# A change to a kernel

A Trainium2 kernel in Tile. Each change is traced through the code before it is run; then its result is given, and at the end why.

## The inputs

From the reference program:

~~~python
D_MODEL = 1024
BATCH = 1
SEQ = 2048
DEPTH = 2
DEC_BATCH = 8
DEC_SEQ = 4
PAST_LEN = 16384
PAGE_SIZE = 128
N_MIXERS = 2
N_ATTN_LAYERS = (DEPTH + 1) // 2
N_LRU_LAYERS = DEPTH // 2
N_HEADS = 8
N_KV_HEADS = 2
HEAD_DIM = D_MODEL // N_HEADS
ATTN_WIDTH = N_HEADS * HEAD_DIM
KV_WIDTH = N_KV_HEADS * HEAD_DIM
N_IDX_HEADS = 16
IDX_DIM = 64
TOPK_MAX = 256
ROPE_THETA = 500000.0
ROT_FRAC = 4
Q_BLOCK = 128
ATTN_SPLITS = (ATTN_WIDTH, KV_WIDTH, KV_WIDTH, N_IDX_HEADS * IDX_DIM, IDX_DIM, N_IDX_HEADS, ATTN_WIDTH)
IN_A = sum(ATTN_SPLITS)
LRU_WIDTH = D_MODEL
N_LRU_BLOCKS = 4
LRU_BLOCK = LRU_WIDTH // N_LRU_BLOCKS
CONV_W = 4
LRU_C = 8.0
EPS = 1e-6
POOL_SLACK = 1.25
kernel_name = "hybrid_dsa_rglru_adaln_step"
F32 = jnp.float32
~~~

The reference program's inputs, by name, type and shape:

~~~text
x_prompt: float32 [1, 2048, 1024]
x_sample: float32 [8, 4, 1024]
cache_k: float32 [1, 1280, 128, 2, 128]
cache_v: float32 [1, 1280, 128, 2, 128]
cache_idx_k: float32 [1, 1280, 128, 64]
state_conv: float32 [1, 8, 3, 1024]
state_h: float32 [1, 8, 1024]
page_table: int32 [8, 128]
c_prompt: float32 [1, 1024]
c_sample: float32 [8, 1024]
norm_g: float32 [2, 1024]
ada_w: float32 [2, 1024, 3072]
ada_b: float32 [2, 3072]
attn_w_in: float32 [1, 1024, 3664]
attn_q_norm: float32 [1, 128]
attn_k_norm: float32 [1, 128]
attn_w_out: float32 [1, 1024, 1024]
lru_w_in: float32 [1, 1024, 2048]
lru_conv_w: float32 [1, 4, 1024]
lru_conv_b: float32 [1, 1024]
lru_w_a: float32 [1, 4, 256, 256]
lru_b_a: float32 [1, 1024]
lru_w_x: float32 [1, 4, 256, 256]
lru_b_x: float32 [1, 1024]
lru_lam: float32 [1, 1024]
lru_w_out: float32 [1, 1024, 1024]
~~~

## The kernel

This version passes the check below. Parts that the changes do not touch are left out, as marked.

~~~python
import math
from contextlib import ExitStack
import numpy as np
import concourse.bass as bass
import concourse.tile as tile
from concourse import mybir
from concourse._compat import with_exitstack
F32 = mybir.dt.float32
F32R = mybir.dt.float32r
BF16 = mybir.dt.bfloat16
I32 = mybir.dt.int32
U32 = mybir.dt.uint32
# ... lines 13 to 15 left out
PSUM = bass.MemoryType.PSUM
DRAM = bass.MemoryType.DRAM
P = 128
D = 1024
S = 2048
NT = S // P
KT = D // P
H = 8
HD = 128
IH = 16
ID = 64
NB = 8
TD = 4
RS = NB * TD
# ... lines 30 to 33 left out
NEG = -1.0e30
# ... lines 35 to 47 left out
def _inv_cdf(p):
    lo, hi = -12.0, 12.0
    for _ in range(200):
# ... lines 51 to 56 left out
def _constants():
    c = {}
    r = np.arange(P)
    c["ident"] = np.eye(P, dtype=np.float32)
    c["causal"] = np.where(r[None, :] <= r[:, None], 0.0, NEG).astype(np.float32)
    z = np.zeros((P, NT), np.float32)
    cf = np.zeros((P, NT), np.float32)
    for t in range(2 * P, S):
# ... lines 65 to 74 left out
    c["s_nm"] = np.where((r[:, None] < 4) & (j4[None, :] < r[:, None]), NEG, 0.0).astype(np.float32)
# ... lines 76 to 89 left out
    for order in (
        ["ident", "causal", "tk_z", "tk_c", "tk_h", "iota9"],
# ... lines 92 to 100 left out
_ROPE_P = np.ascontiguousarray(
    _rope_table(np.arange(S)).reshape(NT, P, 64).transpose(1, 0, 2).reshape(P, NT * 64)
)
_ROPE_S = np.ascontiguousarray(np.tile(_rope_table(PAST + np.arange(TD)), (NB, 1)))
# ... lines 105 to 111 left out
def rope(k, eng, z, nh, d, tab, tmp_pool, rows=P):
# ... lines 113 to 115 left out
    t1 = tmp_pool.tile([P, nh, r], F32, tag=f"rp1_{nh * r}", name="rp1")[:rows]
    t2 = tmp_pool.tile([P, nh, r], F32, tag=f"rp2_{nh * r}", name="rp2")[:rows]
# ... lines 118 to 135 left out
def rstd(k, pool, ss, n, rows, cols, tag):
    ms = pool.tile([P, cols], F32, tag=f"ms_{tag}", name="ms")[:rows]
    rs = pool.tile([P, cols], F32, tag=f"rs_{tag}", name="rs")[:rows]
    k.nc.vector.tensor_scalar(ms, ss, 1.0 / n, EPS, ALU.mult, ALU.add)
    k.nc.gpsimd.tensor_tensor(rs, ms, k.mhalf[:rows, :cols], ALU.pow)
# ... lines 141 to 146 left out
def setup(k, ctx, tc):
# ... lines 148 to 159 left out
    nc.vector.tensor_copy(k.ident_r, k.ident)
# ... lines 161 to 169 left out
def cond_t(k, pool, pps):
# ... lines 171 to 174 left out
    nc.scalar.activation(c, c, AF.Silu, bias=0.0, scale=1.0)
    ps = pps.tile([P, 512], F32, tag="z", name="cps")
    for j in range(KT):
        nc.tensor.transpose(ps[:, j * 16 : j * 16 + 9], c[:, j * P : (j + 1) * P], k.ident[:9, :9])
# ... lines 179 to 182 left out
def ada(k, li, pool, wpool, pps):
# ... lines 184 to 186 left out
    for part, name in ((1, "s"), (0, "b"), (2, "gate")):
        for half in range(2):
# ... lines 189 to 196 left out
            rows = pool.tile([41, 512], F32, tag="mrow", name="mrow")
            nc.vector.tensor_tensor(rows, ps[:41, :], ab, ALU.add)
            if name == "s":
                g = pool.tile([41, 512], F32, tag="grow", name="grow")
                nc.scalar.dma_start(g, dram_ap(k.a["norm_g"], li * D + n0, [[0, 41], [1, 512]]))
                nc.vector.scalar_tensor_tensor(rows, rows, k.one9[:41], g, ALU.add, ALU.mult)
            sl = slice(n0, n0 + 512)
            pb = pps.tile([P, 512], F32, tag="z", name="bps")
            nc.tensor.matmul(pb[:RS], k.s_e9[:41, :], rows, start=True, stop=True)
# ... lines 206 to 209 left out
            nc.tensor.matmul(pb[:1], k.sel0[:41, 0:1], rows, start=True, stop=True)
# ... lines 211 to 213 left out
def make_h(k, x, s, b, pool, pps, tpool, eng):
# ... lines 215 to 217 left out
    nc.scalar.activation(h, x, AF.Square, bias=0.0, scale=1.0, accum_out=ss)
# ... lines 219 to 223 left out
    for c in range(2):
        ps = pps.tile([P, 4, P], F32, tag="tr", name="htr")
        for j in range(4):
            nc.tensor.transpose(ps[:, j, :], h[:, (4 * c + j) * P : (4 * c + j + 1) * P], k.ident)
        split_ps(k, hi[:, 4 * c : 4 * c + 4, :], lo[:, 4 * c : 4 * c + 4, :], ps)
    return hi, lo
def load_w(k, src, row_stride, c0, w, wpool, engs, base=0):
    nc = k.nc
    out = []
    for kk in range(0, KT, 2):
# ... lines 234 to 239 left out
        out.append((hi, lo))
# ... lines 241 to 244 left out
    mm(ps, ah, bh, start=start, stop=False)
    mm(ps, ah, bl, start=False, stop=False)
    mm(ps, al, bh, start=False, stop=stop)
def evac_in(k, gi, i, ps, pool, eng):
# ... lines 249 to 251 left out
    rows = slice(i * P, (i + 1) * P)
    if gi == 0:
# ... lines 254 to 257 left out
        nc.scalar.activation(aw, w, AF.Abs, bias=0.0, scale=1.0 / 32.0)
        sg = k.sg_all[:, i, :]
        nc.vector.tensor_scalar(sg, w, 0.0, 2.0, ALU.is_ge, ALU.mult)
        nc.vector.tensor_scalar(sg, sg, -1.0, None, ALU.add)
        rope(k, eng, z, 1, ID, tab, pool)
        nc.sync.dma_start(k.o["ik_prompt"][rows, :], z[:, 0, :])
        off, n = G0 - a, b - G0
    elif gi in (1, 2):
# ... lines 266 to 272 left out
    elif gi in (3, 4, 5):
# ... lines 274 to 276 left out
        if gi == 3:
            nc.scalar.dma_start(k.o["v_prompt"][rows, :], z[:, 2:4, :].rearrange("p h d -> p (h d)"))
        sq = pool.tile([P, nh, HD], F32, tag="sq", name="sq", bufs=1)
        nc.scalar.activation(sq, z[:, :nh, :], AF.Square, bias=0.0, scale=1.0)
# ... lines 281 to 287 left out
        if gi == 3:
            nc.sync.dma_start(k.o["k_prompt"][rows, :], z[:, :nh, :].rearrange("p h d -> p (h d)"))
# ... lines 290 to 295 left out
    nc.scalar.activation(g[:, :n], ps[:, off : off + n], AF.Silu, bias=0.0, scale=1.0)
    c0 = a + off - G0
    nc.scalar.dma_start(k.g_d[i][:, c0 : c0 + n], g[:, :n])
def sample_h(k, li, x, pool, pps, tag):
    nc = k.nc
    ss = pool.tile([P, 2], F32, tag="sh_ss", name="sh_ss")
    for half in range(2):
        junk = pool.tile([P, 512], F32, tag="u", name="junk")
        nc.scalar.activation(junk[:RS], x[half], AF.Square, bias=0.0, scale=1.0, accum_out=ss[:RS, half : half + 1])
# ... lines 305 to 314 left out
    ps = pps.tile([P, KT, RS], F32, tag="tr", name="shps")
    for j in range(KT):
        nc.tensor.transpose(ps[:, j, :], x[j // 4][:, j % 4 * P : (j % 4 + 1) * P], k.ident[:RS, :RS])
# ... lines 318 to 325 left out
    ps = pst[:RS, :]
# ... lines 327 to 329 left out
    with k.tc.high_priority(offset=AHEAD):
        sample_evac(k, gi, ps, pool)
def sample_evac(k, gi, ps, pool):
# ... lines 333 to 341 left out
    elif gi in (1, 2):
# ... lines 343 to 346 left out
    elif gi in (3, 4, 5):
# ... lines 348 to 353 left out
        nc.scalar.activation(sq, z[:, :nh, :], AF.Square, bias=0.0, scale=1.0)
# ... lines 355 to 371 left out
    nc.scalar.activation(g[:, :n], ps[:, off : off + n], AF.Silu, bias=0.0, scale=1.0)
    c0 = a + off - G0
    nc.sync.dma_start(k.sg_d[:, c0 : c0 + n], g[:, :n])
def sample_scores(k, pool, pps):
    nc = k.nc
    V = nc.vector
# ... lines 378 to 381 left out
    ps = pps.tile([P, 512], F32, tag="st", name="ptps")
    nc.tensor.transpose(ps[:, 0:8], ptf, k.ident[:8, :8])
    V.tensor_copy(k.pages, ps[:, 0:8])
    idx = pool.tile([P, 8, NB], I32, tag="s_idx", name="s_idx", bufs=1)
# ... lines 386 to 391 left out
    for o in range(2):
        for m in range(8):
            c0 = (2 * m + o) * ID
            nc.tensor.transpose(qps[:, o, m, :], qf[:, c0 : c0 + 2 * ID], k.ident[:RS, :RS])
    bd = pool.tile([P, NB, 2, TD, IH], F32, tag="bd", name="bd", bufs=1)
    V.memset(bd, 0.0)
    for par in range(2):
        pr = slice(par * 64, par * 64 + 64)
# ... lines 400 to 408 left out
    V.tensor_tensor(
        wm, k.s_w.unsqueeze(1).to_broadcast([RS, RS, IH]), k.ident[:RS, :RS].unsqueeze(2).to_broadcast([RS, RS, IH]), ALU.mult
    )
    ps = pps.tile([P, 512], F32, tag="st", name="s_wps")
    nc.tensor.matmul(ps, k.ones128[:RS], wm.rearrange("p r h -> p (r h)"), start=True, stop=True)
    wb = pool.tile([P, NB, TD * IH], F32, tag="s_wb", name="s_wb", bufs=1)
    V.tensor_copy(wb.rearrange("p b c -> p (b c)"), ps)
    ps = pps.tile([P, 512], F32, tag="st", name="s_kps")
    nc.tensor.transpose(ps[:ID, 0:RS], k.s_ki[:, 0, :], k.ident[:RS, :RS])
    kn = pool.tile([ID, RS], F32, tag="s_kn", name="s_kn", bufs=1)
    V.tensor_copy(kn, ps[:ID, 0:RS])
    ps = pps.tile([P, 512], F32, tag="sd", name="s_nps")
    for b in range(NB):
# ... lines 422 to 429 left out
    V.tensor_tensor(sn3, sn3, k.s_nm[:TD].unsqueeze(1).to_broadcast([TD, NB, TD]), ALU.add)
    rows = bass.AP(tensor=k.a["cache_idx_k"].tensor, offset=0, ap=[[1024, 1280 * 8], [1, 1024]])
    for b in range(NB):
        for e in range(8):
            raw = pool.tile([P, 1024], F32, tag="s_raw", name="s_raw")
            nc.gpsimd.indirect_dma_start(
                out=raw, out_offset=None, in_=rows, in_offset=bass.IndirectOffsetOnAxis(ap=idx[:, e, b : b + 1], axis=0)
            )
            for g in range(2):
                tp = pps.tile([P, 4, P], F32, tag="st", name="s_tp")
                for j in range(4):
                    nc.tensor.transpose(tp[:, j, :], raw[:, (g * 4 + j) * P : (g * 4 + j + 1) * P], k.ident)
# ... lines 442 to 455 left out
def sample_threshold(k, pool, pps):
    nc = k.nc
    V = nc.vector
    u, cand, m, f, keep = (pool.tile([P, RS], I32, tag=f"st_{x}", name=f"st_{x}", bufs=1) for x in "ucmfk")
    cnt = pool.tile([P, RS], F32, tag="st_cnt", name="st_cnt", bufs=1)
    cn = pool.tile([TD, RS], F32, tag="st_cn", name="st_cn", bufs=1)
    junk = pool.tile([P, P], BF16, tag="st_junk", name="st_junk", bufs=1)
# ... lines 463 to 470 left out
    def total(op, ps):
        V.tensor_tensor(cn, k.SN, fT[:TD], op)
        V.tensor_tensor(cnt[:TD], cnt[:TD], cn, ALU.add)
        nc.tensor.matmul(ps[:, 0:RS], k.ones128, cnt, start=True, stop=True)
        return ps[:, 0:RS]
    def count(op, ps):
        for r in range(RS):
            V.tensor_scalar(junk, k.SC[:, r, :], fT[:, r : r + 1], None, op, ALU.add, accum_out=cnt[:, r : r + 1])
        return total(op, ps)
    def count_top(op, ps):
        V.tensor_tensor(ge, C, fT.unsqueeze(2).to_broadcast([P, RS, 16]), op)
        V.tensor_reduce(cnt, ge, AX.X, ALU.add)
        return total(op, ps)
    def bisect(counter, ps):
        V.memset(u, 0)
        for bit in range(31, -1, -1):
            V.tensor_scalar(cand, u, top if bit == 31 else 1 << bit, None, ALU.bitwise_or)
            to_float(cand)
            V.tensor_scalar(keep, counter(ALU.is_ge, ps), TOPK - 0.5, None, ALU.is_ge)
# ... lines 490 to 494 left out
    ps = pps.tile([P, 512], F32, tag="sd", name="st_ps")
# ... lines 496 to 498 left out
    for hf in range(2):
        V.tensor_tensor(full[:, hf, :], C[:, :, hf * 8 + 7], fT, ALU.is_ge)
# ... lines 501 to 511 left out
    V.tensor_scalar(k.s_need, count(ALU.is_gt, ps4), -1.0, float(TOPK), ALU.mult, ALU.add)
def sample_select(k, pool, pps):
    nc = k.nc
    V = nc.vector
    def t32(name, n=1, dt=F32):
        return pool.tile([P, RS * n], dt, tag=f"ss_{name}", name=f"ss_{name}", bufs=1)
    thr, need = k.sT, k.s_need
    mnew = pool.tile([TD, RS, TD], F32, tag="ss_mnew", name="ss_mnew", bufs=1)
    V.tensor_tensor(
        mnew, k.SN.unsqueeze(2).to_broadcast([TD, RS, TD]), k.ident[:TD, :TD].unsqueeze(1).to_broadcast([TD, RS, TD]), ALU.mult
    )
    new = t32("new", 4)
    ps = pps.tile([P, 512], F32, tag="st", name="ss_nps")
# ... lines 525 to 528 left out
    fl = pool.tile([P, NB], I32, tag="ss_fl", name="ss_fl", bufs=1)
    pc, ph = (pool.tile([P, NB], F32, tag=f"ss_p{x}", name=f"ss_p{x}", bufs=1) for x in "ch")
# ... lines 531 to 536 left out
    for j, x in ((P, ph), (P + 1, pc)):
        V.tensor_copy(R[:, :, j].rearrange("p (b t) -> p b t", t=TD), x.unsqueeze(2).to_broadcast([P, NB, TD]))
# ... lines 539 to 542 left out
    for q in range(4):
        rr = slice(q * HR, (q + 1) * HR)
# ... lines 545 to 547 left out
        V.tensor_tensor(gt, x, bc, ALU.is_gt)
# ... lines 549 to 559 left out
        V.tensor_tensor(rank, rank, need[:, rr].unsqueeze(2).to_broadcast([P, HR, P]), ALU.is_le)
# ... lines 561 to 572 left out
    V.tensor_tensor(ngt3, new3, thr.unsqueeze(2).to_broadcast([P, RS, TD]), ALU.is_gt)
    V.tensor_tensor(neq3, new3, thr.unsqueeze(2).to_broadcast([P, RS, TD]), ALU.is_equal)
    V.tensor_tensor(run, need, teq, ALU.subtract)
    ok = t32("ok")
    for j in range(TD):
        V.scalar_tensor_tensor(ok, run, 0.5, neq3[:, :, j], ALU.is_ge, ALU.mult)
# ... lines 579 to 585 left out
    V.tensor_tensor(ms[:, :RS].rearrange("p (b t) -> p b t", t=TD), npast.rearrange("p (b t) -> p b t", t=TD), rt.to_broadcast([P, NB, TD]), ALU.mult)
    V.tensor_reduce(k.s_np, ms[:, :RS].rearrange("p (b t) -> p b t", t=TD), AX.X, ALU.add)
    V.tensor_scalar(ngt, ngt, -1.0, -NEG, ALU.add, ALU.mult)
    for j in range(TD):
        m4 = ms[:, :RS].rearrange("p (b t) -> p b t", t=TD)
        V.tensor_tensor(m4, ngt3[:, :, j].rearrange("p (b t) -> p b t", t=TD), rt.to_broadcast([P, NB, TD]), ALU.mult)
# ... lines 592 to 594 left out
    for r in range(RS):
        ge = pool.tile([P, 256], F32, tag="ss_ge", name="ss_ge")
        oh = pool.tile([P, 256], BF16, tag="ss_oh", name="ss_oh")
        V.tensor_scalar(ge, k.iota256, base[:, r : r + 1], None, ALU.is_ge)
        V.scalar_tensor_tensor(oh, k.iota256, cum[:, r : r + 1], ge, ALU.is_lt, ALU.mult)
        ps = pps.tile([P, 2, 256], F32, tag="sd", name="ss_ohps")
        for hf in range(2):
            nc.tensor.matmul(ps[:, hf, 0:130], oh[:, hf * P : (hf + 1) * P], R[:, r, :], start=True, stop=True)
        junk = pool.tile([P, P], BF16, tag="ss_junk", name="ss_junk", bufs=1)
        for hf in range(2):
            V.tensor_scalar(junk, ps[:, hf, 0:P], k.s_slot[:, hf : hf + 1], None, ALU.is_le, ALU.add, accum_out=tok[:, hf, r : r + 1])
# ... lines 606 to 610 left out
def sample_attend(k, pool, pps):
    nc = k.nc
    V = nc.vector
    scale = HD ** -0.5
    tr = {}
    for name, src in (("q", k.sq_d), ("g", k.sg_d)):
        ps = pps.tile([P, H, RS], F32, tag="st", name="sa_tp")
        for half in range(2):
            row = pool.tile([P, 512], F32, tag="sa_kT", name="sa_row")[:RS]
            nc.sync.dma_start(row, src[:, half * 512 : half * 512 + 512])
            for h in range(4):
                nc.tensor.transpose(ps[:, half * 4 + h, :], row[:, h * HD : (h + 1) * HD], k.ident[:RS, :RS])
        t = pool.tile([P, H, RS], F32, tag=f"sa_{name}T", name=f"sa_{name}T", bufs=1)
# ... lines 624 to 627 left out
    ps = pps.tile([P, 2, RS], F32, tag="st", name="sa_knp")
    for kv in range(2):
        nc.tensor.transpose(ps[:, kv, :], kn[:, kv, :], k.ident[:RS, :RS])
# ... lines 631 to 636 left out
    for b in range(NB):
        vs = {}
        bt = slice(b * TD, b * TD + TD)
# ... lines 640 to 642 left out
        s_ps = [pps.tile([P, 512], F32, tag="sd", name="sa_s") for _ in range(2)]
# ... lines 644 to 646 left out
        for t in range(TD):
            r = b * TD + t
            ktp = pps.tile([P, 2, 2, P], F32, tag="st", name="sa_ktp")
            for hf in range(2):
# ... lines 651 to 656 left out
                for kv in range(2):
                    nc.tensor.transpose(ktp[:, kv, hf, :], kr[:, kv * HD : (kv + 1) * HD], k.ident)
# ... lines 659 to 666 left out
        mask = pool.tile([P, 256], F32, tag="sa_m", name="sa_m", bufs=1)
        V.tensor_scalar(mask, k.iota256, k.s_np[:, b : b + 1], NEG, ALU.is_ge, ALU.mult)
        mx = pool.tile([P, 2], F32, tag="sa_mx", name="sa_mx")
        sm = pool.tile([P, 2], F32, tag="sa_sm", name="sa_sm")
        for kv in range(2):
            V.tensor_tensor(row[:, kv, 0:256], s_ps[kv][:, 0:256], mask, ALU.add)
            V.tensor_tensor(row[:, kv, 256:260], s_ps[kv][:, 256:260], k.s_new[:, b, :], ALU.add)
        V.tensor_reduce(mx, row, AX.X, ALU.max)
        V.tensor_scalar(mx, mx, -scale, None, ALU.mult)
        for kv in range(2):
            nc.scalar.activation(row[:, kv, :], row[:, kv, :], AF.Exp, bias=mx[:, kv : kv + 1], scale=scale, accum_out=sm[:, kv : kv + 1])
# ... lines 678 to 681 left out
        for kv in range(2):
            for hf in range(2):
                nc.tensor.transpose(pp[:, kv, hf, :], row[:, kv, hf * P : (hf + 1) * P], k.ident)
            nc.tensor.transpose(pn[:TD, kv, :], row[:, kv, 256:260], k.ident)
# ... lines 686 to 704 left out
        for kv in range(2):
            nc.tensor.transpose(ot[:, kv].rearrange("p t h -> p (t h)"), o[:, kv, :], k.ident)
# ... lines 707 to 713 left out
def phase_a(k):
    nc, tc = k.nc, k.tc
    with ExitStack() as es:
        pool = es.enter_context(tc.tile_pool(name="a_w", bufs=2))
        sp = es.enter_context(tc.tile_pool(name="a_s", bufs=1, side="right"))
        k.sT = sp.tile([P, RS], F32, tag="sT", name="sT")
        k.s_need = sp.tile([P, RS], F32, tag="s_need", name="s_need")
        k.pages = sp.tile([P, NB], F32, tag="pages", name="pages")
        k.ones128 = sp.tile([P, P], F32, tag="ones128", name="ones128")
        nc.gpsimd.memset(k.ones128, 1.0)
        k.s_rows = sp.tile([P, 2, RS], I32, tag="s_rows", name="s_rows")
        k.s_np = sp.tile([P, NB], F32, tag="s_np", name="s_np")
        k.s_new = sp.tile([P, NB, TD], F32, tag="s_new", name="s_new")
        k.s_ki = sp.tile([RS, 1, ID], F32, tag="s_ki", name="s_ki")
        k.s_w = sp.tile([RS, IH], F32, tag="s_w", name="s_w")
        wpool = es.enter_context(tc.tile_pool(name="a_wt", bufs=4))
        bc = es.enter_context(tc.tile_pool(name="a_bc", bufs=1))
        pps = es.enter_context(tc.tile_pool(name="a_ps", bufs=2, space=PSUM))
# ... lines 732 to 743 left out
        with tc.tile_pool(name="a_ada", bufs=2) as ap:
# ... lines 745 to 756 left out
        with tc.tile_pool(name="a_sc", bufs=2, side="right") as scp:
# ... lines 758 to 763 left out
        with tc.tile_pool(name="a_st", bufs=2, side="right") as ssp:
            sample_threshold(k, ssp, pps)
        with tc.tile_pool(name="a_ss", bufs=1, side="right") as ssp:
# ... lines 767 to 770 left out
        for hf in range(2):
            hs = []
            if hf == 1:
                with tc.tile_pool(name="a_ada1", bufs=1, side="right") as ap:
                    ada(k, 1, ap, wpool, pps)
                    with tc.tile_pool(name="a_sa", bufs=2, side="right") as ssp:
                        sample_attend(k, ssp, pps)
            for i in range(hf * half, (hf + 1) * half):
                x = pool.tile([P, D], F32, tag="x", name="x")
                nc.sync.dma_start(x, k.a["x_prompt"][i * P : (i + 1) * P, :])
                hs.append(make_h(k, x, s_bc, b_bc, pool, pps, tpool, nc.vector if hf else nc.gpsimd))
            for gi, (a, b) in enumerate(GROUPS):
# ... lines 783 to 785 left out
                for n in range(half):
                    i = hf * half + n
                    ps = pps.tile([P, 512], F32, tag="z", name="zps")
                    for kk in range(KT):
                        hi, lo = hs[n]
# ... lines 791 to 797 left out
def widths(n):
    out = []
    at = 0
    while n - at > 512:
        w = 384 if n - at == 640 else 512
        out.append((at, w))
        at += w
    out.append((at, n - at))
    return out
def prep_keys(k, kt, pool, pd):
    nc = k.nc
    rows = slice(kt * P, (kt + 1) * P)
    kv = pool.tile([P, 2, HD], F32, tag="kload", name="kload")
    nc.sync.dma_start(kv, k.o["k_prompt"][rows, :].rearrange("p (h d) -> p h d", h=2))
    nc.scalar.dma_start(k.v_sb[kt], k.o["v_prompt"][rows, :])
    ik = pool.tile([P, 2, ID], F32, tag="ikload", name="ikload")
    for j in range(2):
        nc.sync.dma_start(ik[:, j, :], k.o["ik_prompt"][rows, :])
    ps = pd.tile([P, 4, P], F32, tag="dots", name="kps")
    for j in range(2):
        nc.tensor.transpose(ps[:, j, :], kv[:, j, :], k.ident)
    nc.tensor.transpose(ps[:, 2, :], ik.rearrange("p a d -> p (a d)"), k.ident)
    kc = slice(kt * P, (kt + 1) * P)
# ... lines 821 to 825 left out
    qi = pool.tile([P, 4, ID], F32, tag="qiload", name="qiload")
    nc.sync.dma_start(qi, k.qi_d[qt][:, hh * 256 : hh * 256 + 256].rearrange("p (h d) -> p h d", d=ID))
    qs = pool.tile([P, 4, 2 * ID], F32R, tag="qis", name="qis")
# ... lines 829 to 831 left out
    ps = pd.tile([P, 4, P], F32, tag="dots", name="qips")
# ... lines 833 to 836 left out
def indexer(k, tiles, scores, pool, spool, pd):
    nc = k.nc
    units = [(qt, c, w) for qt in tiles for c, w in widths((qt + 1) * P)]
    qT, sc = {}, {}
    todo = [(qt, hh) for qt in tiles for hh in range(4)]
# ... lines 842 to 845 left out
    def head(u, h):
        qt, c, w = units[u]
        if qt not in sc:
            sc[qt] = spool.tile([P, S], F32, tag="score", name="score")
            scores.append(sc[qt])
        acc = sc[qt][:, c : c + w]
        q = qT[qt, h // 4][:, h % 4, :]
        ps = pd.tile([P, 512], F32, tag="dots", name="dots")
        nc.tensor.matmul(ps[:, :w], q, k.ki_hi[:, c : c + w], start=True, stop=False)
        nc.tensor.matmul(ps[:, :w], q, k.ki_lo[:, c : c + w], start=False, stop=True)
        eng, tag, bufs = (nc.gpsimd, "relu_g", 2) if h < GP_HEADS else (nc.vector, "relu", 3)
        r = pool.tile([P, 512], F32, tag=tag, name="relu", bufs=bufs)
        nc.scalar.activation(r[:, :w], ps[:, :w], AF.Relu, bias=0.0, scale=1.0)
# ... lines 859 to 870 left out
    for u, (qt, c, w) in enumerate(units):
        for n, h in enumerate(range(GP_HEADS, IH)):
# ... lines 873 to 883 left out
def topk(k, tiles, scores, pool, mpool, spool):
    nc = k.nc
    V = nc.vector
    G = len(tiles)
# ... lines 888 to 891 left out
    for j, qt in enumerate(tiles):
        n = min(512, qt * P)
        V.bn_stats(st[:, j, :], scores[j][:, :n])
# ... lines 895 to 897 left out
    t0, t1 = tiles[0], tiles[-1] + 1
    V.tensor_tensor(sl, sd, k.tk_c[:, t0:t1], ALU.mult)
    cur = pool.tile([P, 2, G], F32, tag="tk_cur", name="tk_cur")
    T, cnt = cur[:, 0, :], cur[:, 1, :]
    V.tensor_tensor(T, sd, k.tk_z[:, t0:t1], ALU.mult)
    V.tensor_tensor(T, T, mv[:, :, 0], ALU.add)
    lo = pool.tile([P, 2, G], F32, tag="tk_lo", name="tk_lo")
    hi = pool.tile([P, 2, G], F32, tag="tk_hi", name="tk_hi")
    V.memset(lo, 0.0)
    V.memset(lo[:, 1, :], 1.0e9)
    V.memset(hi, 0.0)
    V.memset(hi[:, 1, :], -1.0e9)
# ... lines 910 to 921 stand in the diff
        V.copy_predicated(lo, up.to_broadcast([P, 2, G]), cur)
        V.copy_predicated(hi, dn.to_broadcast([P, 2, G]), cur)
        V.scalar_tensor_tensor(tn, cnt, mid, sl, ALU.subtract, ALU.mult)
        V.tensor_tensor(tn, tn, T, ALU.add)
        V.tensor_tensor(den, lo[:, 1, :], hi[:, 1, :], ALU.subtract)
        V.reciprocal(rec, den)
        V.scalar_tensor_tensor(fr, lo[:, 1, :], mid, rec, ALU.subtract, ALU.mult)
        V.tensor_tensor(dh, hi[:, 0, :], lo[:, 0, :], ALU.subtract)
        V.tensor_tensor(fr, fr, dh, ALU.mult)
        V.tensor_tensor(fr, fr, lo[:, 0, :], ALU.add)
        V.tensor_scalar(br[:, 0, :], den, 1.0e8, None, ALU.is_lt)
        V.copy_predicated(tn, br[:, 0, :], fr)
        V.tensor_scalar(e, cnt, mid, None, ALU.subtract)
        V.tensor_tensor(e, e, e, ALU.mult)
# ... lines 936 to 977 stand in the diff
    u, cand, m, f, keep = (pool.tile([P, G], I32, tag=f"tx_{x}", name=f"tx_{x}", bufs=1) for x in "ucmfk")
    cnt = pool.tile([P, G], F32, tag="tx_cnt", name="tx_cnt", bufs=1)
    V.memset(u, 0)
    top = -(1 << 31)
    def to_float(src):
        V.tensor_scalar(m, src, 31, None, ALU.arith_shift_right)
        V.tensor_scalar(m, m, -1, top, ALU.bitwise_xor, ALU.bitwise_or)
        V.tensor_tensor(f, src, m, ALU.bitwise_xor)
    for bit in range(31, -1, -1):
        V.tensor_scalar(cand, u, top if bit == 31 else 1 << bit, None, ALU.bitwise_or)
        to_float(cand)
# ... lines 989 to 1011 stand in the diff
    q = pool.tile([P, 4, HD], F32, tag="qload", name="qload")
    nc.sync.dma_start(q, k.q_d[qt][:, cols].rearrange("p (h d) -> p h d", d=HD))
    u = Ctx()
    u.qt, u.kv, u.mask, u.cols = qt, kv, mask, cols
    u.g = pool.tile([P, 512], F32, tag="gload", name="gload")
    nc.sync.dma_start(u.g, k.g_d[qt][:, cols])
    ps = pps.tile([P, 4, P], F32, tag="t", name="qps")
    for j in range(4):
        nc.tensor.transpose(ps[:, j, :], q[:, j, :], k.ident)
    u.qh = pool.tile([P, 4, P], F32R, tag="qTh", name="qTh")
    u.ql = pool.tile([P, 4, P], F32R, tag="qTl", name="qTl")
    split_ps(k, u.qh, u.ql, ps)
    u.sums = pool.tile([P, 4], F32, tag="sums", name="sums")
    return u
def attend_scores(k, u, j, pool, spool, pqk):
# ... lines 1027 to 1033 stand in the diff
        mm3(k, s[:, :w], (u.qh[:, j, :], u.ql[:, j, :]), (k.kT_hi[:, u.kv, c : c + w], k.kT_lo[:, u.kv, c : c + w]), True, True)
        nm = pool.tile([P, 1], F32, tag="mx", name="mx", bufs=4)
        nc.vector.tensor_tensor_reduce(
            sp[:, c : c + w], s[:, :w], u.mask[:, c : c + w], 1.0, -3.0e38 if mx is None else mx, ALU.add, ALU.max, nm
        )
        mx = nm
    neg = pool.tile([P, 1], F32, tag="neg", name="neg", bufs=4)
    nc.gpsimd.tensor_scalar(neg, mx, -scale, 0.0, ALU.mult, ALU.add)
    nc.scalar.activation(sp[:, :L], sp[:, :L], AF.Exp, bias=neg, scale=scale, accum_out=u.sums[:, j : j + 1])
    return sp
def attend_values(k, u, j, sp, pool, pps, po):
# ... lines 1045 to 1047 left out
    for k0 in range(0, u.qt + 1, 4):
        n = min(4, u.qt + 1 - k0)
        pt_ps = pps.tile([P, 4, P], F32, tag="t", name="pt_ps")
        for i in range(n):
            nc.tensor.transpose(pt_ps[:, i, :], sp[:, (k0 + i) * P : (k0 + i + 1) * P], k.ident)
# ... lines 1053 to 1059 left out
    if j == 3:
# ... lines 1061 to 1063 left out
        for h in range(4):
            c = slice(h * HD, (h + 1) * HD)
            nc.vector.scalar_tensor_tensor(og[:, c], u.o[:, h, :], rs[:, h : h + 1], u.g[:, c], ALU.mult, ALU.mult)
        nc.scalar.dma_start(k.o_d[u.qt][:, u.cols], og)
def phase_b(k):
    nc, tc = k.nc, k.tc
    with ExitStack() as es:
        pool = es.enter_context(tc.tile_pool(name="b_w", reuse_waits="tile", bufs=2))
        kp = es.enter_context(tc.tile_pool(name="b_k", reuse_waits="tile", bufs=1))
        spool = es.enter_context(tc.tile_pool(name="b_s", reuse_waits="tile", bufs=4))
        mpool = es.enter_context(tc.tile_pool(name="b_m", reuse_waits="tile", bufs=4))
        pd = es.enter_context(tc.tile_pool(name="b_pd", reuse_waits="tile", bufs=3, space=PSUM))
        pqk = es.enter_context(tc.tile_pool(name="b_pqk", reuse_waits="tile", bufs=2, space=PSUM))
        pps = es.enter_context(tc.tile_pool(name="b_pt", reuse_waits="tile", bufs=2, space=PSUM))
        po = es.enter_context(tc.tile_pool(name="b_po", reuse_waits="tile", bufs=1, space=PSUM))
        k.kT_hi = kp.tile([P, 2, S], F32R, tag="kT_hi", name="kT_hi")
        k.kT_lo = kp.tile([P, 2, S], F32R, tag="kT_lo", name="kT_lo")
        k.ki_hi = kp.tile([P, S], F32R, tag="ki_hi", name="ki_hi")
        k.ki_lo = kp.tile([P, S], F32R, tag="ki_lo", name="ki_lo")
        k.v_sb = [kp.tile([P, 256], F32, tag=f"v{i}", name=f"v{i}") for i in range(NT)]
        def run(tiles, masks):
            todo = [(qt, kv, mk) for qt, mk in zip(tiles, masks) for kv in range(2)]
            units = [attend_unit(k, *todo[0], pool, pps)]
            last = None
            for n in range(4 * len(todo)):
                u = units[n // 4]
                sp = attend_scores(k, u, n % 4, pool, spool, pqk)
                if n % 4 == 2 and n // 4 + 1 < len(todo):
                    units.append(attend_unit(k, *todo[n // 4 + 1], pool, pps))
                if last:
                    attend_values(k, *last, pool, pps, po)
                last = (u, n % 4, sp)
# ... lines 1096 to 1098 left out
        def merge(*parts):
            at = [[0, n, total] for n, (_, total) in enumerate(parts) if total]
# ... lines 1101 to 1108 left out
        masks = []
        for qt in (0, 1):
            mk = mpool.tile([P, S], BF16, tag="mask", name="mask")
            if qt:
                nc.gpsimd.memset(mk[:, :P], 0.0)
            nc.gpsimd.tensor_copy(mk[:, qt * P : (qt + 1) * P], k.causal)
            masks.append(mk)
        ready = 0
        scores = None
        before = None
# ... lines 1119 to 1125 stand in the diff
                parts.append((run(*before), 8 * sum(t + 1 for t in before[0])))
            old = scores
            if gi + 1 < len(groups):
                for i in range(ready, groups[gi + 1][-1] + 1):
                    prep_keys(k, i, pool, pd)
                ready = max(ready, groups[gi + 1][-1] + 1)
                scores = []
                n = sum(4 * w for t in groups[gi + 1] for _, w in widths((t + 1) * P))
# ... lines 1134 to 1146 stand in the diff
    srcs = [
        (k.a["lru_conv_w"], 0), (k.a["lru_conv_w"], D), (k.a["lru_conv_w"], 2 * D), (k.a["lru_conv_w"], 3 * D),
        (k.a["lru_conv_b"], 0), (k.a["lru_b_a"], 0), (k.a["lru_b_x"], 0), (k.a["lru_lam"], 0),
    ]
    for j, (t, off) in enumerate(srcs):
        nc.sync.dma_start(rows[:, j, :], dram_ap(t, off, [[P, 8], [1, P]]))
    ps = pps.tile([P, 512], F32, tag="t", name="lcps")
    for j in range(8):
        nc.tensor.transpose(ps[:, j * 8 : j * 8 + 8], rows[:, j, :], k.ident[:8, :8])
    cols = k.lp.tile([P, 8, 8], F32, tag="lcols", name="lcols")
    nc.vector.tensor_copy(cols, ps[:, :64].rearrange("p (j f) -> p j f", f=8))
    k.cw = [cols[:, j, :] for j in range(4)]
    k.cb = cols[:, 4, :]
    k.hba = k.lp.tile([P, 8], F32, tag="hba", name="hba")
    k.hbx = k.lp.tile([P, 8], F32, tag="hbx", name="hbx")
    nc.vector.tensor_scalar(k.hba, cols[:, 5, :], 0.5, None, ALU.mult)
    nc.vector.tensor_scalar(k.hbx, cols[:, 6, :], 0.5, None, ALU.mult)
    lam = cols[:, 7, :]
    e = pool.tile([P, 8], F32, tag="lam_e", name="lam_e")
    nc.scalar.activation(e, lam, AF.Abs, bias=0.0, scale=1.0)
    nc.scalar.activation(e, e, AF.Exp, bias=0.0, scale=-1.0)
    den = pool.tile([P, 8], F32, tag="lam_d", name="lam_d")
    nc.vector.tensor_scalar(den, e, 2.0, None, ALU.add)
    nc.vector.reciprocal(den, den)
    y = pool.tile([P, 8], F32, tag="lam_y", name="lam_y")
    nc.vector.tensor_tensor(y, e, den, ALU.mult)
    w = pool.tile([P, 8], F32, tag="lam_w", name="lam_w")
    nc.vector.tensor_tensor(w, y, y, ALU.mult)
    acc = pool.tile([P, 8], F32, tag="lam_a", name="lam_a")
    nc.vector.tensor_scalar(acc, w, 1.0 / 17.0, 1.0 / 15.0, ALU.mult, ALU.add)
    for n in (13, 11, 9, 7, 5, 3, 1):
        nc.vector.tensor_tensor(acc, acc, w, ALU.mult)
        nc.vector.tensor_scalar(acc, acc, 1.0 / n, None, ALU.add)
    nc.vector.tensor_tensor(acc, acc, y, ALU.mult)
    m = pool.tile([P, 8], F32, tag="lam_m", name="lam_m")
    nc.vector.tensor_scalar(m, lam, -1.0, 0.0, ALU.mult, ALU.max)
    nc.vector.tensor_scalar(acc, acc, 4.0, None, ALU.mult)
    k.ql = k.lp.tile([P, 8], F32, tag="ql", name="ql")
    nc.vector.scalar_tensor_tensor(k.ql, m, 2.0, acc, ALU.mult, ALU.add)
# ... lines 1186 to 1190 left out
        for dt, tag, bufs in ((F32, "wraw", 5), (F32R, "whi", 10), (F32R, "wlo", 10))
# ... lines 1192 to 1198 left out
def to_T(k, src, act, n, pps):
    nc = k.nc
    hi, lo = act
    for c in range(2):
        ps = pps.tile([P, 4, P], F32, tag="tr", name="tps")
        for j in range(4):
            nc.tensor.transpose(ps[:, j, :], src[:, (4 * c + j) * P : (4 * c + j + 1) * P], k.ident)
        split_ps(k, hi[:, 4 * c : 4 * c + 4, n * P : (n + 1) * P], lo[:, 4 * c : 4 * c + 4, n * P : (n + 1) * P], ps)
def sample_out(k, li, ps, half, x, y, pool):
    nc = k.nc
    sl = slice(half * 512, half * 512 + 512)
    g = pool.tile([P, 512], F32, tag="u", name="so_g")
# ... lines 1211 to 1219 stand in the diff
    for f in range(KT):
        nc.tensor.transpose(ps[:, f, 0:24], cs[:, f * P : (f + 1) * P], k.ident[:24, :24])
        nc.tensor.transpose(ps[:, f, 24:32], hs[:, f * P : (f + 1) * P], k.ident[:8, :8])
    k.s_old = k.lp.tile([P, KT, NB, 3], F32, tag="s_old", name="s_old")
    nc.vector.tensor_copy(k.s_old, ps[:, :, 0:24].rearrange("p f (b j) -> p f b j", j=3))
    k.s_h0 = k.lp.tile([P, KT, NB], F32, tag="s_h0", name="s_h0")
    nc.vector.tensor_copy(k.s_h0, ps[:, :, 24:32])
def sample_lru(k, nb, ps_in, gemm_gate, pool):
    nc = k.nc
    V = nc.vector
    def t(name, dt=F32):
        return pool.tile([P, 2, RS], dt, tag=f"sl_{name}", name=f"sl_{name}", bufs=1)
    gg, xc, r, i, rc = (t(x) for x in ("gg", "xc", "r", "i", "rc"))
    xh, xl = t("xh", F32R), t("xl", F32R)
    fs = slice(nb * 2, nb * 2 + 2)
    nc.scalar.activation(gg, ps_in[:, 1], AF.Tanh, bias=0.0, scale=0.5)
# ... lines 1236 to 1246 left out
    for j in range(2):
        f = nb * 2 + j
        fc = slice(f, f + 1)
        nc.scalar.activation(r[:, j, :], ps_ri[:, 0, j, :], AF.Tanh, bias=k.hba[:, fc], scale=0.5)
        nc.scalar.activation(i[:, j, :], ps_ri[:, 1, j, :], AF.Tanh, bias=k.hbx[:, fc], scale=0.5)
        nc.scalar.activation(r[:, j, :], r[:, j, :], AF.Tanh, bias=k.ql[:, fc], scale=k.ql[:, fc])
    V.tensor_scalar(rc, r, 1.0, None, ALU.add)
    V.reciprocal(rc, rc)
    nc.scalar.activation(r, r, AF.Sqrt, bias=0.0, scale=1.0)
# ... lines 1256 to 1270 left out
def sample_state_out(k, pool, pps):
# ... lines 1272 to 1274 left out
    for f in range(KT):
        ps = pps.tile([P, 512], F32, tag="z", name="seps")
        ce = pool.tile([P, 24], F32, tag="se_c", name="se_c")
        nc.vector.tensor_copy(ce.rearrange("p (b j) -> p b j", j=3), k.s_xb[:, f, :, 4:7])
        nc.tensor.transpose(ps[:24, 0:P], ce, k.ident)
        nc.tensor.transpose(ps[:NB, P : 2 * P], k.s_h0[:, f, :], k.ident)
        nc.vector.tensor_copy(co[:24, f * P : (f + 1) * P], ps[:24, 0:P])
        nc.vector.tensor_copy(ho[:NB, f * P : (f + 1) * P], ps[:NB, P : 2 * P])
    nc.sync.dma_start(k.o["conv_sample"], co[:24])
    nc.sync.dma_start(k.o["h_sample"], ho[:NB])
def phase_c(k):
    nc, tc = k.nc, k.tc
    V = nc.vector
    with ExitStack() as es:
# ... lines 1289 to 1297 left out
        k.s_xb = one.tile([P, KT, NB, 7], F32, tag="s_xb", name="s_xb")
# ... lines 1299 to 1310 left out
        def row_gemm(act, weight, half, sample):
            ps = [px.tile([P, 512], F32, tag="zo", name="ops") for _ in range(4)]
            pss = pz.tile([P, 512], F32, tag="z", name="sops") if sample else None
            for kk in range(KT):
# ... lines 1315 to 1317 left out
                for n in range(4):
                    sl = slice(n * P, (n + 1) * P)
# ... lines 1320 to 1330 left out
        def out_proj(ch, act):
            tiles = [ch * 4 + n for n in range(4)]
            if ch == 0:
                s_x = [pool.tile([P, 515], F32, tag="xb", name="s_x")[:RS, :512] for _ in range(2)]
                for half in range(2):
                    nc.sync.dma_start(s_x[half], k.a["x_sample"][:, half * 512 : half * 512 + 512])
            x1 = [pool.tile([P, D], F32, tag="row", name="x1", bufs=4) for _ in tiles]
            for half in range(2):
                sl = slice(half * 512, half * 512 + 512)
                ps, pss = row_gemm(act, k.a["attn_w_out"], half, k.ogT if ch == 0 else None)
                with tc.high_priority(offset=AHEAD):
                    for n, i in enumerate(tiles):
# ... lines 1343 to 1353 left out
        def norm(ch, act, x1):
            for n, x in enumerate(x1):
                nc.scalar.dma_start(k.x1_d[ch * 4 + n], x)
                junk = pool.tile([P, D], BF16, tag="junk", name="junk", bufs=1)
                ss = pool.tile([P, 1], F32, tag="ss", name="ss")
                nc.scalar.activation(junk, x, AF.Square, bias=0.0, scale=1.0, accum_out=ss)
# ... lines 1360 to 1363 left out
        def lru(ch, nb, hT, uT):
            sample = ch == 0
            sps = px.tile([P, 2, 2, 2, RS], F32, tag="zo", name="sps") if sample else None
            def columns(part):
                ps = [pz.tile([P, 512], F32, tag="z", name="zps") for _ in range(2)]
# ... lines 1369 to 1381 left out
            for j, ps in enumerate(columns(0)):
# ... lines 1383 to 1388 left out
                nc.scalar.activation(xc, xb[:, 3:515], AF.Identity, bias=k.cb[:, f : f + 1], scale=k.cw[3][:, f : f + 1])
# ... lines 1390 to 1395 left out
                xcs.append((xc, xh, xl))
            for ps in columns(1):
                th = pool.tile([P, 512], F32, tag="th", name="thg")
                nc.scalar.activation(th, ps, AF.Tanh, bias=0.0, scale=0.5)
                g = pool.tile([P, 512], F32, tag="gg", name="gg", bufs=2)
                V.scalar_tensor_tensor(g, th, 1.0, ps, ALU.add, ALU.mult)
                gs.append(g)
            if nb == 3 and ch + 1 < NC:
                nxt.append(load_o(ch + 1))
            wg = [
                load_split(k, wpool, dram_ap(k.a[n], nb * 65536, [[256, P], [P * 256, 2], [1, 256]]), q)
                for q, n in enumerate(("lru_w_a", "lru_w_x"))
# ... lines 1408 to 1416 left out
            for j in range(2):
                f = nb * 2 + j
                fc = slice(f, f + 1)
                th = []
                for q, hb in ((0, k.hba), (1, k.hbx)):
# ... lines 1422 to 1424 left out
                    nc.scalar.activation(t, ps, AF.Tanh, bias=hb[:, fc], scale=0.5)
                    th.append(t)
                xc = xcs[j][0]
                u = pool.tile([P, 512], F32, tag="u", name="u")
                nc.scalar.activation(u, th[0], AF.Tanh, bias=k.ql[:, fc], scale=k.ql[:, fc])
# ... lines 1430 to 1432 left out
                nc.scalar.activation(u, u, AF.Sqrt, bias=0.0, scale=1.0)
# ... lines 1434 to 1445 left out
        def lru_out(ch, half, uT):
            sl = slice(half * 512, half * 512 + 512)
# ... lines 1448 to 1462 left out
        NC = S // 512
# ... lines 1464 to 1481 left out
        ps = ptr.tile([P, 4, P], F32, tag="tr", name="endps")
        for r in range(3):
            nc.tensor.transpose(ps[:8, r, :], tail[:, :, r], k.ident)
        nc.tensor.transpose(ps[:8, 3, :], hst, k.ident)
# ... lines 1486 to 1500 left out
_INS = [
    "x_prompt", "x_sample", "cache_k", "cache_v", "cache_idx_k", "state_conv", "state_h", "page_table",
# ... lines 1503 to 1505 left out
_SHAPES = {
    "x_prompt": (S, D), "x_sample": (RS, D), "c_prompt": (1, D), "c_sample": (NB, D),
    "cache_k": (1280 * 128, 256), "cache_v": (1280 * 128, 256), "cache_idx_k": (1280 * 128, 64),
}
_OUTS = [
    ("y_prompt", (S, D), (1, S, D)), ("y_sample", (RS, D), (NB, TD, D)),
    ("k_prompt", (S, 256), (1, 1, S, 2, HD)), ("v_prompt", (S, 256), (1, 1, S, 2, HD)),
    ("ik_prompt", (S, ID), (1, 1, S, ID)),
    ("k_sample", (RS, 256), (1, NB, TD, 2, HD)), ("v_sample", (RS, 256), (1, NB, TD, 2, HD)),
    ("ik_sample", (RS, ID), (1, NB, TD, ID)),
    ("conv_prompt", (3, D), (1, 1, 3, D)), ("h_prompt", (1, D), (1, 1, D)),
    ("conv_sample", (NB * 3, D), (1, NB, 3, D)), ("h_sample", (NB, D), (1, NB, D)),
]
def kernel(**inputs):
# ... lines 1520 to 1531 left out
    for name, shape, _ in _OUTS:
# ... lines 1533 to 1536 left out
    return tuple(r.results[0][f"out_{name}"].reshape(shape) for name, _, shape in _OUTS)
~~~

## The check

Each version is built for the chip and then run in the instruction-level simulator with its race detector on. The run must end, and the outputs must be finite and agree with the reference within bounds. A version can fail by a data race, a semaphore race, a deadlock, NaN or inf, wrong values, a read of memory that it has not written, or a refusal by the build. The simulator fills memory that was never written with NaN and refuses most reads of bytes that still belong to an earlier tile. Tile gives a tile its slot at its first write; tiles of one tag take their slots in the order in which the code first writes them, while other ready work may be reordered; a deadlock over slots is found when the kernel is built.

## Change 1, to the kernel above

~~~diff
--- before.py
+++ after.py
@@ -910,12 +910,12 @@
     mid = TOPK - 3.5
     up, dn, br, bad = (pool.tile([P, 1, G], I32, tag=f"tk_{x}", name=f"tk_{x}") for x in ("up", "dn", "br", "bad"))
     den, rec, fr, dh, tn, e = (small(x) for x in ("den", "rec", "fr", "dh", "tn", "e"))
-    junk = pool.tile([P, S], BF16, tag="tk_junk", name="tk_junk", bufs=1)
+    masks = [mpool.tile([P, S], BF16, tag="mask", name="mask") for _ in tiles]
     sgn = small("sgn")
     for _ in range(TK_ROUNDS - 1):
         for j, qt in enumerate(tiles):
             L = (qt + 1) * P
-            nc.scalar.activation(junk[:, :L], scores[j][:, :L], AF.Sign, bias=T[:, j : j + 1], scale=-1.0, accum_out=sgn[:, j : j + 1])
+            nc.scalar.activation(masks[j][:, :L], scores[j][:, :L], AF.Sign, bias=T[:, j : j + 1], scale=-1.0, accum_out=sgn[:, j : j + 1])
         V.scalar_tensor_tensor(cnt, sgn, -0.5, k.tk_h[:, t0:t1], ALU.mult, ALU.add)
         V.tensor_scalar(up[:, 0, :], cnt, mid, None, ALU.is_ge)
         V.tensor_scalar(dn[:, 0, :], cnt, mid, None, ALU.is_lt)
@@ -936,42 +936,44 @@
         V.tensor_scalar(bad[:, 0, :], e, 14.0, None, ALU.is_gt)
         V.copy_predicated(T, bad[:, 0, :], tn)
     r, r1, tf, tx, ok = (small(x) for x in ("r", "r1", "tf", "tx", "ok"))
-    masks = []
     for j, qt in enumerate(tiles):
         L = (qt + 1) * P
-        y = spool.tile([P, S], F32, tag="tk_y", name="tk_y", bufs=1)
-        V.tensor_scalar(junk[:, :L], scores[j][:, :L], T[:, j : j + 1], None, ALU.is_ge, ALU.add, accum_out=cnt[:, j : j + 1])
-        V.scalar_tensor_tensor(y[:, :L], junk[:, :L], NEG, scores[j][:, :L], ALU.mult, ALU.add)
+        mk = masks[j][:, :L]
+        V.tensor_scalar(mk, scores[j][:, :L], T[:, j : j + 1], None, ALU.is_ge, ALU.add, accum_out=cnt[:, j : j + 1])
         rj, r1j = r[:, j : j + 1], r1[:, j : j + 1]
         V.tensor_scalar(rj, cnt[:, j : j + 1], -1.0, float(TOPK), ALU.mult, ALU.add)
         V.tensor_scalar(r1j, rj, 1.0, None, ALU.add)
         m9 = pool.tile([P, 9], F32, tag="tk_m9", name="tk_m9")
         V.tensor_copy(m9[:, 0:1], T[:, j : j + 1])
-        V.max(m9[:, 1:9], y[:, :L])
+        m16 = pool.tile([P, 2, 8], F32, tag="tk_m16", name="tk_m16")
+        for n, c in enumerate(range(0, L, S // 2)):
+            c = slice(c, min(L, c + S // 2))
+            y = spool.tile([P, S // 2], F32, tag="tk_y", name="tk_y", bufs=1)[:, : c.stop - c.start]
+            V.scalar_tensor_tensor(y, mk[:, c], NEG, scores[j][:, c], ALU.mult, ALU.add)
+            V.max(m9[:, 1:9] if L <= S // 2 else m16[:, n, :], y)
+        if L > S // 2:
+            V.max(m9[:, 1:9], m16.rearrange("p a b -> p (a b)"))
         pick = pool.tile([P, 9], F32, tag="tk_pick", name="tk_pick")
         V.scalar_tensor_tensor(pick, k.iota9, rj, m9, ALU.is_equal, ALU.mult, accum_out=tf[:, j : j + 1])
         V.scalar_tensor_tensor(pick, k.iota9, r1j, m9, ALU.is_equal, ALU.mult, accum_out=tx[:, j : j + 1])
-        mk = mpool.tile([P, S], BF16, tag="mask", name="mask")
-        V.tensor_scalar(mk[:, :L], scores[j][:, :L], tf[:, j : j + 1], NEG, ALU.is_lt, ALU.mult)
-        masks.append(mk)
+        V.tensor_scalar(mk, scores[j][:, :L], tf[:, j : j + 1], NEG, ALU.is_lt, ALU.mult)
     V.tensor_tensor(ok, tx, tf, ALU.is_lt)
     V.scalar_tensor_tensor(ok, r, 0.0, ok, ALU.is_ge, ALU.mult)
     V.scalar_tensor_tensor(ok, r, 7.0, ok, ALU.is_le, ALU.mult)
     nbad = small("nbad", w=1)
     V.tensor_reduce(nbad, ok, AX.X, ALU.add)
     V.tensor_scalar(nbad, nbad, -1.0, float(G), ALU.mult, ALU.add)
-    return masks, (nbad, junk, y)
-def topk_check(k, tiles, scores, masks, state, pool, pqk):
-    nc = k.nc
-    nbad, junk, y = state
+    return masks, nbad
+def topk_check(k, tiles, scores, masks, nbad, pool, spool, pqk):
+    nc = k.nc
     ps = pqk.tile([P, 512], F32, tag="s", name="flagps")
     nc.tensor.matmul(ps[0:1, 0:1], nbad, k.ones, start=True, stop=True)
     flag = pool.tile([1, 1], I32, tag="tk_flag", name="tk_flag")
     nc.vector.tensor_copy(flag, ps[0:1, 0:1])
     rv = nc.values_load(flag[0:1, 0:1], engines=[mybir.EngineType.DVE], min_val=0, max_val=P * len(tiles))
     with k.tc.If(rv > 0):
-        topk_exact(k, tiles, scores, masks, pool, junk, y)
-def topk_exact(k, tiles, scores, masks, pool, junk, tmp):
+        topk_exact(k, tiles, scores, masks, pool, spool)
+def topk_exact(k, tiles, scores, masks, pool, spool):
     nc = k.nc
     V = nc.vector
     G = len(tiles)
@@ -989,23 +991,28 @@
         for j, qt in enumerate(tiles):
             L = (qt + 1) * P
             V.tensor_scalar(
-                junk[:, :L], scores[j][:, :L], f.bitcast(F32)[:, j : j + 1], None, ALU.is_ge, ALU.add, accum_out=cnt[:, j : j + 1]
+                masks[j][:, :L], scores[j][:, :L], f.bitcast(F32)[:, j : j + 1], None, ALU.is_ge, ALU.add, accum_out=cnt[:, j : j + 1]
             )
         V.tensor_scalar(keep, cnt, TOPK - 0.5, None, ALU.is_ge)
         V.copy_predicated(u, keep, cand)
     to_float(u)
     T = f.bitcast(F32)
+    carry = pool.tile([P, 1], F32, tag="tx_carry", name="tx_carry", bufs=1)
     need = pool.tile([P, G], F32, tag="tx_need", name="tx_need", bufs=1)
     for j, qt in enumerate(tiles):
         L = (qt + 1) * P
         x, mk, t = scores[j][:, :L], masks[j][:, :L], T[:, j : j + 1]
-        V.tensor_scalar(junk[:, :L], x, t, None, ALU.is_gt, ALU.add, accum_out=cnt[:, j : j + 1])
+        V.tensor_scalar(mk, x, t, None, ALU.is_gt, ALU.add, accum_out=cnt[:, j : j + 1])
         V.tensor_scalar(need[:, j : j + 1], cnt[:, j : j + 1], -1.0, float(TOPK), ALU.mult, ALU.add)
         V.tensor_scalar(mk, x, t, None, ALU.is_equal)
-        V.tensor_tensor_scan(tmp[:, :L], mk, mk, 0.0, ALU.add, ALU.bypass)
-        V.scalar_tensor_tensor(tmp[:, :L], tmp[:, :L], need[:, j : j + 1], mk, ALU.is_le, ALU.mult)
-        V.scalar_tensor_tensor(tmp[:, :L], x, t, tmp[:, :L], ALU.is_gt, ALU.add)
-        V.tensor_scalar(mk, tmp[:, :L], -1.0, -NEG, ALU.add, ALU.mult)
+        for c in range(0, L, S // 2):
+            c = slice(c, min(L, c + S // 2))
+            y = spool.tile([P, S // 2], F32, tag="tk_y", name="tk_y", bufs=1)[:, : c.stop - c.start]
+            V.tensor_tensor_scan(y, mk[:, c], mk[:, c], carry if c.start else 0.0, ALU.add, ALU.bypass)
+            V.tensor_copy(carry, y[:, -1:])
+            V.scalar_tensor_tensor(y, y, need[:, j : j + 1], mk[:, c], ALU.is_le, ALU.mult)
+            V.scalar_tensor_tensor(y, x[:, c], t, y, ALU.is_gt, ALU.add)
+            V.tensor_scalar(mk[:, c], y, -1.0, -NEG, ALU.add, ALU.mult)
 def attend_unit(k, qt, kv, mask, pool, pps):
     nc = k.nc
     cols = slice(kv * 512, kv * 512 + 512)
@@ -1027,7 +1034,7 @@
     nc = k.nc
     L = (u.qt + 1) * P
     scale = HD ** -0.5
-    sp = spool.tile([P, S], F32, tag="sp", name="sp", bufs=2)
+    sp = spool.tile([P, S], F32, tag="sp", name="sp", bufs=3)
     mx = None
     for c, w in widths(L):
         s = pqk.tile([P, 512], F32, tag="s", name="s")
@@ -1119,7 +1126,7 @@
         now = (groups[0], masks)
         for gi, tiles in enumerate(groups):
             if gi:
-                masks, state = topk(k, tiles, scores, pool, mpool, spool)
+                masks, nbad = topk(k, tiles, scores, pool, mpool, spool)
                 now = (tiles, masks)
             parts = []
             if before:
@@ -1134,13 +1141,12 @@
                 parts.append((indexer(k, groups[gi + 1], scores, pool, spool, pd), n))
             merge(*parts)
             if gi:
-                topk_check(k, tiles, old, masks, state, pool, pqk)
+                topk_check(k, tiles, old, masks, nbad, pool, spool, pqk)
+            if gi == 3:
+                rows = [spool.tile([P, S // 2], F32, tag="tk_y", name="lrows", bufs=1) for _ in range(3)]
+                lru_consts(k, rows[0][:8].rearrange("p (a b) -> p a b", a=8), pool, pps)
+                sample_lru_state(k, rows[1][: NB * 3], rows[2][:NB], pps)
             before = now
-            if gi == 3:
-                y = spool.tile([P, S], F32, tag="tk_y", name="lrows", bufs=1)
-                lru_consts(k, y[:8, :D].rearrange("p (a b) -> p a b", a=8), pool, pps)
-                y = spool.tile([P, S], F32, tag="tk_y", name="lrows", bufs=1)
-                sample_lru_state(k, y[: NB * 3].rearrange("p (a b) -> p a b", a=2), pps)
         merge((run(*before), 1))
 def lru_consts(k, rows, pool, pps):
     nc = k.nc
@@ -1211,9 +1217,8 @@
     nc.sync.dma_start(g[:RS], k.s_ada[li, "gate"][:, sl])
     nc.vector.tensor_tensor(g[:RS], ps[:RS, :], g[:RS], ALU.mult)
     nc.vector.tensor_tensor(y, g[:RS], x, ALU.add)
-def sample_lru_state(k, rows, pps):
-    nc = k.nc
-    cs, hs = rows[:, 0, :], rows[:NB, 1, :]
+def sample_lru_state(k, cs, hs, pps):
+    nc = k.nc
     nc.sync.dma_start(cs, k.a["state_conv"])
     nc.sync.dma_start(hs, k.a["state_h"])
     ps = pps.tile([P, 512], F32, tag="t", name="slps")[:, : KT * 32].rearrange("p (f c) -> p f c", f=KT)
~~~

### Trace

**Step 1. Hunks in order.**
1. `topk`: the BF16 `tk_junk` tile goes. `masks` is now allocated before the rounds, and the Sign activations write `masks[j][:, :L]`.
2. `topk`: `tk_y` shrinks from [P, 2048] to [P, 1024] F32 with `bufs=1` and is used per chunk. `m16` [P, 2, 8] is new. The final mask overwrites the same tile. `topk` returns `nbad` alone.
3. `topk_check` and `topk_exact` take `spool` in place of `junk` and `y`.
4. `topk_exact`: counts write into the masks. The scan is chunked, with a `carry` [P, 1].
5. `attend_scores`: tag `sp` goes from 2 to 3 slots.
6. `phase_b`: call sites change. At `gi == 3`, three `tk_y` tiles named `lrows` replace two larger ones.
7. `sample_lru_state` takes `cs` and `hs` as two separate tiles.

**Step 2. Mask slots.** Can the earlier first write exhaust `mpool` (`bufs=4`)? The printed first group is tiles 0 and 1, two masks. At iteration 1, `topk` writes two more, and none of the older masks has been released. At iteration 2, `topk` wants two slots. The readers of group 0's masks are in the `run(*before)` part of iteration 1, which precedes it in the code, so two slots come back. At gi the live masks are those of gi-1 and gi, four in all for groups of two. The old code also wrote its masks in `topk`, before that iteration's `run(*before)`. The later group sizes are on lines left out, but the number of live masks is unchanged.

**Step 3. Mask contents.** Does any read meet a stale value? The Sign pass writes `[:L]` on ScalarE, then `V.tensor_scalar(mk, ..., ALU.is_ge, ALU.add, accum_out=...)` overwrites the same range with 0 or 1. The chunk loop reads `mk[:, c]`, then the final `tensor_scalar(mk, ..., tf..., NEG, ...)` overwrites it. These are accesses to one tracked tile, so Tile supplies the waits from ScalarE to VectorE. The count goes to F32 `cnt`, as before. Closed.

**Step 4. Chunked maximum.** For qt=2, L=384: one chunk of 384 goes straight into `m9[:, 1:9]`. For L=1024, `range(0, 1024, 1024)` gives one chunk and the same branch. For L=1152, the chunks are 0:1024 and 1024:1152; `m16[:, 0]` and `m16[:, 1]` each take eight values, and the second max reads all 16. For L=2048 there are two full chunks. The eight largest of a union lie among the eight largest of each part, so `m9` is unchanged. Every `m16` element read was written. The `tk_y` chunks have only VectorE accessors, each consumed before the next one's first write, so one slot serves.

**Step 5. Exact path.** `carry if c.start else 0.0` uses 0.0 for the first chunk and the previous `y[:, -1:]` for the second. `V.tensor_copy(carry, y[:, -1:])` stands before the in-place rewrite of `y`, so it holds the running count. That count is at most 2048, exact in F32. `mk[:, c]` is rewritten only after its own chunk is read, and the next chunk's columns are still the equality flags. `carry` is a [P, 1] operand in SBUF at partition 0, like the other operands, so no mixed quadrants arise. The chunk tiles inside the `If` follow one another on VectorE. The values agree with the old scan.

**Step 6. Space.** `tk_junk` frees 4096 bytes a partition and `tk_y` frees 4096; the third `sp` slot adds 8192. `m16` and `carry` add a little. The total cannot be formed from the printed lines, and the growth is small.

**Step 7. The three `lrows` tiles.** `rows = [spool.tile([P, S // 2], F32, tag="tk_y", name="lrows", bufs=1) for _ in range(3)]` makes three tiles for one slot. The call itself takes no slot; the first writes do.

`rows[0]` is first written by the eight DMAs `nc.sync.dma_start(rows[:, j, :], ...)` in `lru_consts`. Its last readers are the eight transposes into `lcps`. Nothing there needs `rows[1]`, so it releases cleanly. The view `[:8]` with a=8 gives 8 x 8 x 128, as the DMAs expect.

`rows[1]` takes the slot at `nc.sync.dma_start(cs, k.a["state_conv"])`. The next line, `nc.sync.dma_start(hs, k.a["state_h"])`, is the first write of `rows[2]`. It needs the one slot, so it must wait until every accessor of `rows[1]` is done.

**Step 8. Can `rows[1]` be released before `rows[2]` is written?** Its readers are the transposes of `cs` for f=0 to 7, in the loop:
`nc.tensor.transpose(ps[:, f, 0:24], cs[...])` then `nc.tensor.transpose(ps[:, f, 24:32], hs[...])`.

Trip f=0: the `cs` transpose can run; the `hs` transpose needs the DMA into `rows[2]`. Middle trip f=4: the `cs` transpose reads columns 512:640 of `rows[1]` and stands behind four `hs` transposes. Trip f=7: the last reader of `rows[1]` stands behind seven `hs` transposes.

In code order the ring is: the `hs` DMA waits for the release of `rows[1]`; that release waits for the `cs` transpose of f=7; that follows the `hs` transpose of f=0; and that waits for the `hs` DMA.

**Step 9. Could reordering open the ring?** The `cs` transposes do not read `hs`, so if the scheduler moved all eight ahead, the slot would be freed. All sixteen write one PSUM tile, `slps`, in a view of 8 x 32 F32 = 1024 bytes in a single bank. Tile tracks PSUM by bank, and two TensorE accesses to one bank are held in queue order. With that order kept, f=1 of `cs` cannot pass f=0 of `hs`, and the ring stays closed. The Trainium skill does not say how the scheduler treats disjoint columns of one tile, so some doubt remains. The old code held `cs` and `hs` in one tile, `rows[:, 0, :]` and `rows[:NB, 1, :]`, so no wait lay between the two loads.

**Step 10. Remaining places.** The third `sp` slot only loosens a wait. The `gi == 3` block moving above `before = now` changes nothing it reads. `topk_check` passes `spool`, which is in scope in `phase_b`.

**Step 11. Weighing.** The masks, the chunked maximum and the carry hold. The fault met first is the slot ring in `sample_lru_state`: two tiles live together in a tag with one slot. The forecast is a deadlock over slots, found at build time; it would be escaped only if the builder hoists the `cs` transposes over the `hs` ones within one bank.

Verdict before the run: it deadlocks (chance of passing: 23 in 100).

### Result

The version deadlocked.

~~~text
DeadlockException: Deadlock detected!
Tile lrows_18348 (needed by I-18405, InstDMACopy from kernel.py::1223) is waiting for a slot of tag 'tk_y' of pool 'b_s' (bufs=1); all of that tag's slots are held by lrows_18347.
Tile qis_21762 (needed by I-21763, InstTensorScalarPtr from kernel.py::829) is waiting for a slot of tag 'qis' (without tag= or offset=, a tile's tag is its name) of pool 'b_w' (bufs=2); all of that tag's slots are held by qis_21683, qis_21719.
Tile qiload_23332 (needed by I-23333, InstDMACopy from kernel.py::827) is waiting for a slot of tag 'qiload' (without tag= or offset=, a tile's tag is its name) of pool 'b_w' (bufs=2); all of that tag's slots are held by qiload_21760, qiload_23320.
Tile qload_22119 (needed by I-22120, InstDMACopy from kernel.py::1020) is waiting for a slot of tag 'qload' (without tag= or offset=, a tile's tag is its name) of pool 'b_w' (bufs=2); all of that tag's slots are held by qload_21182, qload_21606.
Tile gload_21608 (needed by I-21609, InstDMACopy from kernel.py::1024) is waiting for a slot of tag 'gload' (without tag= or offset=, a tile's tag is its name) of pool 'b_w' (bufs=2); all of that tag's slots are held by gload_20896, gload_21184.
Tile score_20996 (needed by I-21002, InstTensorScalarPtr from kernel.py::861) is waiting for a slot of tag 'score' (without tag= or offset=, a tile's tag is its name) of pool 'b_s' (bufs=4); all of that tag's slots are held by score_16563, score_17128, score_18684, score_19351.
Tile relu_21019 (needed by I-21020, InstActivation from kernel.py::858) is waiting for a slot of tag 'relu_g' of pool 'b_w' (bufs=2); all of that tag's slots are held by relu_21000, relu_21006.
Tile relu_21037 (needed by I-21038, InstActivation from kernel.py::858) is waiting for a slot of tag 'relu' (without tag= or offset=, a tile's tag is its name) of pool 'b_w' (bufs=3); all of that tag's slots are held by relu_21013, relu_21025, relu_21031.
[cut]
~~~

## Trying a fix

Steps 7 and 8 found this ring: in the message's first line, the DMA at line 1223 into `lrows_18348` is `hs`, `rows[2]`, and the holder `lrows_18347` is `cs`, `rows[1]`; `tk_y` has `bufs=1`. Both need one tile. The message ends cut.

~~~diff
--- before.py
+++ after.py
@@ -1144,7 +1144,7 @@
                 topk_check(k, tiles, old, masks, nbad, pool, spool, pqk)
             if gi == 3:
-                rows = [spool.tile([P, S // 2], F32, tag="tk_y", name="lrows", bufs=1) for _ in range(3)]
+                rows = [spool.tile([P, S // 2], F32, tag="tk_y", name="lrows", bufs=1) for _ in range(2)]
                 lru_consts(k, rows[0][:8].rearrange("p (a b) -> p a b", a=8), pool, pps)
-                sample_lru_state(k, rows[1][: NB * 3], rows[2][:NB], pps)
+                sample_lru_state(k, rows[1][:RS], pps)
             before = now
         merge((run(*before), 1))
@@ -1218,12 +1218,11 @@
     nc.vector.tensor_tensor(g[:RS], ps[:RS, :], g[:RS], ALU.mult)
     nc.vector.tensor_tensor(y, g[:RS], x, ALU.add)
-def sample_lru_state(k, cs, hs, pps):
-    nc = k.nc
-    nc.sync.dma_start(cs, k.a["state_conv"])
-    nc.sync.dma_start(hs, k.a["state_h"])
+def sample_lru_state(k, rows, pps):
+    nc = k.nc
+    nc.sync.dma_start(rows[: NB * 3], k.a["state_conv"])
+    nc.sync.dma_start(rows[NB * 3 :], k.a["state_h"])
     ps = pps.tile([P, 512], F32, tag="t", name="slps")[:, : KT * 32].rearrange("p (f c) -> p f c", f=KT)
     for f in range(KT):
-        nc.tensor.transpose(ps[:, f, 0:24], cs[:, f * P : (f + 1) * P], k.ident[:24, :24])
-        nc.tensor.transpose(ps[:, f, 24:32], hs[:, f * P : (f + 1) * P], k.ident[:8, :8])
+        nc.tensor.transpose(ps[:, f, :], rows[:, f * P : (f + 1) * P], k.ident[:RS, :RS])
     k.s_old = k.lp.tile([P, KT, NB, 3], F32, tag="s_old", name="s_old")
     nc.vector.tensor_copy(k.s_old, ps[:, :, 0:24].rearrange("p f (b j) -> p f b j", j=3))
~~~

The 24 `state_conv` rows and 8 `state_h` rows fill partitions 0 to 31 of one tile, so no slot wait lies between their loads. One 32-row transpose per block starts at partition 0 and fills columns 0 to 31 of `ps[:, f, :]`, as both copies expect. No space is added. The remaining risk is a fault the deadlock hid: the scan's `carry`, or another slot ring; steps 2 to 5 make these less likely. Chance of passing: 88 in 100.

The patched version passed the check.

The run confirms that the ring is gone and that nothing it hid fails the check; the patched version was not run on a chip. The patch cures the fault and gives up only the separate `cs` and `hs` tiles, while both loads stay. "Both need one tile" is too strong: a second slot, or all `cs` transposes placed before the `hs` load, would also open the ring. No run tested `carry` or the third `sp` slot alone.

## Why change 1 failed

The deciding rule comes from the check's text: a tile takes its slot at its first write, so with one slot the next tile's first write waits until every reader of the earlier tile is done. Before the change these lines were safe because `cs` and `hs` were views of one tile: no wait for a slot lay between the two loads, and the transposes could alternate freely.

On a chip. The build stops while the instructions are being ordered, so no program exists and nothing reaches a chip.

The trace in hindsight. Steps 7 and 8 decided it, and they hold: three tiles were set against one slot, and the interleaved transposes were then walked at f=0, 4 and 7. Step 6's sum holds for its main terms: 4096 plus 4096 bytes freed match the 8192 added by the third `sp` slot.

Step 1 says that `topk` returns `nbad` alone, which is false: the line is `return masks, nbad`. Step 2 carried the printed first group's two tiles over to later groups, whose sizes stand on lines left out, so its mask count is an assumption. Step 9 left open whether the `cs` transposes would be hoisted over the `hs` ones; the build stopped with the slot still held, so they did not all get ahead. Sharing a bank adds nothing beyond queue order between two TensorE accesses, and the message does not say what held the transposes in that order. The patched version has no second load waiting for a slot, so it does not depend on the answer.

To carry over. When a change splits one tile into more tiles of a tag than the tag has slots, check that every access to a tile can finish before the first write of the tile that takes over its slot; readers interleaved in one loop, as the `cs` and `hs` transposes here, can close a ring.
